# A change to a kernel

A Trainium2 kernel in Tile. Each change is traced through the code before it is run; then its result is given, and at the end why.

## The inputs

From the reference program:

~~~python
D_MODEL = 1024
BATCH = 1
SEQ = 1024
DEPTH = 1
CHUNK = 64
Q_BLOCK = 128
MAX_STREAM_OFFSET = 65536
LRU_WIDTH = D_MODEL
LRU_BLOCKS = 8
CONV_WIDTH = 4
LRU_C = 8.0
ATTN_HEADS = 8
ATTN_HEAD_DIM = D_MODEL // (2 * ATTN_HEADS)
ATTN_V_DIM = 2 * ATTN_HEAD_DIM
ATTN_QK_WIDTH = ATTN_HEADS * 2 * ATTN_HEAD_DIM
ATTN_WIDTH = ATTN_HEADS * ATTN_V_DIM
ROPE_THETA = 500000.0
ROT_DIMS = ATTN_HEAD_DIM // 4
MEM_TOKENS = 256
MEM_HEADS = 4
MEM_HEAD_DIM = 128
MEM_WIDTH = MEM_HEADS * MEM_HEAD_DIM
N_GROUPS = 4
EXPERTS_PER_GROUP = 8
N_EXPERTS = N_GROUPS * EXPERTS_PER_GROUP
TOP_K = 2
EXPERT_FF = 512
EXPERT_BLOCK = 128
IN_WIDTHS = (LRU_WIDTH, LRU_WIDTH, ATTN_QK_WIDTH, ATTN_QK_WIDTH, ATTN_WIDTH, D_MODEL, D_MODEL)
EPS = 1e-6
NEG_INF = -1e30
kernel_name = "hybrid_rglru_diffattn_hiermoe_block"
~~~

The reference program's inputs, by name, type and shape:

~~~text
x: float32 [1, 1024, 1024]
mem: float32 [1, 256, 1024]
positions: int32 [1, 1024]
norm_mix: float32 [1, 1024]
w_in: float32 [1, 1024, 7168]
conv_w: float32 [1, 4, 1024]
conv_b: float32 [1, 1024]
lru_wa: float32 [1, 8, 128, 128]
lru_ba: float32 [1, 1024]
lru_wx: float32 [1, 8, 128, 128]
lru_bx: float32 [1, 1024]
lru_lambda: float32 [1, 1024]
w_lru_o: float32 [1, 1024, 1024]
q_norm: float32 [1, 64]
k_norm: float32 [1, 64]
lambda_q1: float32 [1, 64]
lambda_k1: float32 [1, 64]
lambda_q2: float32 [1, 64]
lambda_k2: float32 [1, 64]
subln: float32 [1, 128]
w_attn_o: float32 [1, 1024, 1024]
w_out: float32 [1, 1024, 1024]
norm_cx: float32 [1, 1024]
norm_mem: float32 [1, 1024]
w_cq: float32 [1, 1024, 512]
w_ckv: float32 [1, 1024, 1024]
cq_norm: float32 [1, 128]
ck_norm: float32 [1, 128]
w_co: float32 [1, 512, 1024]
norm_ffn: float32 [1, 1024]
w_group: float32 [1, 1024, 4]
b_group: float32 [1, 4]
w_router: float32 [1, 1024, 32]
b_router: float32 [1, 32]
w_gate_up: float32 [1, 32, 1024, 1024]
w_down: float32 [1, 32, 512, 1024]
~~~

## The kernel

This version passes the check below. Parts that the changes do not touch are left out, as marked.

~~~python
import math
from contextlib import ExitStack
import numpy as np
import concourse.bass as bass
import concourse.tile as tile
from concourse import mybir
from concourse._compat import with_exitstack
from concourse.masks import make_identity
F32 = mybir.dt.float32
F32R = mybir.dt.float32r
BF = mybir.dt.bfloat16
I32 = mybir.dt.int32
AF = mybir.ActivationFunctionType
OP = mybir.AluOpType
AX = mybir.AxisListType
PSUM = bass.MemoryType.PSUM
T = 1024
D = 1024
P = 128
NB = T // P
NH = 8
NE = 32
MT = 256
CAP = 96
EPS = 1e-6
NEG = -1e30
INV_FREQ = [math.exp(float(np.float32(-math.log(500000.0)) * np.float32(i) / np.float32(8))) for i in range(8)]
LAMBDA_INIT = 0.2
C_NMIX, C_NMEM = 0, 8
C_CW = 16
C_CB, C_BA, C_BX, C_LAM = 48, 56, 64, 72
C_QN, C_KN, C_SUB, C_CQ, C_CK, C_BR = 80, 81, 82, 83, 84, 85
NVEC = 86
R_GC, R_GS, R_L = 0, 64, 128
NROW = 384
class Weights:
    def __init__(self, nc, tc, pool, pieces):
        self.nc, self.tc, self.pool, self.pieces = nc, tc, pool, pieces
        self.raw, self.hl, self.h_ins, self.dma = {}, {}, [], []
        self.flying = 0
        self.loaded = self.split = self.used = 0
        self.load_ahead, self.split_ahead = 2, 2
        self.anchor, self.want, self.last, self.floor = None, False, None, None
    def after(self, ins, to, sync=False):
        self.tc.add_manual_dep(
            ins.ins, to.ins.name,
            mybir.DependencyInfo(mybir.DependencyClass.Sync if sync else mybir.DependencyClass.NoSync,
                                 mybir.DependencyReason.DATA),
            reason="bound the run-ahead of the weight stream")
    def load(self):
        while self.loaded < min(len(self.pieces), self.split + self.load_ahead):
            i = self.loaded
            t = self.pool.tile([P, 1024], F32, tag="s", name=f"wraw{i}")
# ... lines 54 to 64 left out
    def split_one(self):
# ... lines 66 to 70 left out
        h = self.pool.tile([P, 1024], F32R, tag="s", name=f"wh{i}")
        l = self.pool.tile([P, 1024], F32R, tag="s", name=f"wl{i}")
# ... lines 73 to 77 left out
        self.hl[i] = (h, l)
        self.split += 1
        self.load()
    def prefetch(self, n):
        self.floor, self.load_ahead = self.last, n
        self.load()
    def seen(self, ins):
        self.last = ins
        if self.want:
            self.anchor, self.want = ins, False
    def tick(self, n=100):
        self.load()
        for _ in range(n):
            if self.split < min(len(self.pieces), self.used + self.split_ahead):
                self.split_one()
    def take(self, n=1):
        while self.split < self.used + n:
            self.split_one()
        r = [self.hl.pop(self.used + j) for j in range(n)]
        self.used += n
        self.want = True
        return r
@with_exitstack
def block_kernel(ctx, tc, a):
    nc = tc.nc
    NS = 51
    cp = ctx.enter_context(tc.tile_pool(name="cp", bufs=1))
    S = ctx.enter_context(tc.tile_pool(name="S", bufs=NS))
    sm = ctx.enter_context(tc.tile_pool(name="sm", bufs=4))
    GB = 0
    pb1 = ctx.enter_context(tc.tile_pool(name="pb1", bufs=4 - GB, space=PSUM))
    if GB:
        pbg = ctx.enter_context(tc.tile_pool(name="pbg", bufs=GB, space=PSUM))
    pb2 = ctx.enter_context(tc.tile_pool(name="pb2", bufs=2, space=PSUM))
    dp = ctx.enter_context(tc.tile_pool(name="dp", bufs=1, space=bass.MemoryType.DRAM))
    V, A, G, E = nc.vector, nc.scalar, nc.gpsimd, nc.tensor
    def slot(name, dt=F32, shape=(P, 1024)):
        return S.tile(list(shape), dt, tag="s", name=name)
    def bank(name, dt=F32, shape=(P, 512)):
        return pb1.tile(list(shape), dt, tag="b1", name=name)
    def bank2(name, dt=F32, shape=(P, 1024)):
        return pb2.tile(list(shape), dt, tag="b2", name=name)
    def f(x):
        return x.bitcast(F32)
    def mm3(out, lh, ll, rh, rl, start, stop):
        W.seen(E.matmul(out, lh, rh, start=start, stop=False))
        E.matmul(out, lh, rl, start=False, stop=False)
        E.matmul(out, ll, rh, start=False, stop=stop)
# ... lines 126 to 134 left out
    EARLY = [1, 4]
    for c in EARLY:
        pieces += [wcm[c], wcm[8 + c]]
    LSEQ = ("I00 I01 I02 G00 X00 G01 I10 I11 X01 G10 X02 I20 X03 I12 G11 G20 X10 I21 I22 X11 X12 G21 "
# ... lines 139 to 150 left out
    for hf in range(2):
# ... lines 152 to 159 left out
    W = Weights(nc, tc, S, pieces)
# ... lines 161 to 167 left out
    vec = cp.tile([P, NVEC], F32, name="vec")
# ... lines 169 to 172 left out
    posi = cp.tile([P, NB], I32, name="posi")
    nc.gpsimd.dma_start(posi, a["pos"])
    ident = cp.tile([P, P], F32, name="ident")
    make_identity(nc, ident)
    negh = cp.tile([P, 16], F32, name="negh")
    G.memset(negh, -0.5)
    ebase = cp.tile([P, 8], F32, name="ebase")
    G.memset(ebase, math.e)
    ones1 = cp.tile([P, 1], F32, name="ones1")
    G.memset(ones1, 1.0)
    def rstd_of(ss, n, cnt, name):
        t = sm.tile([P, 16], F32, tag="rs0", name=name + "m")
        r = sm.tile([P, 16], F32, tag="rs1", name=name + "r")
        G.tensor_scalar(t[:, :n], ss, 1.0 / cnt, EPS, op0=OP.mult, op1=OP.add)
        G.tensor_tensor(r[:, :n], t[:, :n], negh[:, :n], op=OP.pow)
        return r
    def sumsq(src, name, junk=None):
        junk = slot(name + "j", BF) if junk is None else junk
        ss = sm.tile([P, 16], F32, tag="ss", name=name + "s")
        A.activation(junk, src, AF.Square, accum_out=ss[:, 0:1])
        return ss
    def norm_rows(src, dst, name):
        ss = sumsq(src, name)
        r = rstd_of(ss[:, 0:1], 1, D, name)
        V.tensor_scalar(dst, src, r[:, 0:1], None, op0=OP.mult)
    def transposed(srcs, gain, dst_h, dst_l, name, nk=8):
        n = len(srcs) * P
        for k in range(nk):
            ps = bank(f"{name}p{k}")
            for j, s in enumerate(srcs):
                E.transpose(ps[:, j * P:(j + 1) * P], s[:, k * P:(k + 1) * P], ident)
            h, l = dst_h(k), dst_l(k)
            A.activation(h, ps[:, :n], AF.Copy, scale=gain[:, k:k + 1])
            V.scalar_tensor_tensor(l, ps[:, :n], gain[:, k:k + 1], f(h), op0=OP.mult, op1=OP.subtract)
# ... lines 207 to 215 left out
    def second_half():
        transposed(x_t[4:8], gmix, lambda k: hH[k][:, 512:], lambda k: hL[k][:, 512:], "t1b")
# ... lines 218 to 221 left out
    for _ in range(5):
# ... lines 223 to 233 left out
    MAGIC = 12582912.0
    V.tensor_scalar(kk, ang, 1.0 / (2 * math.pi), MAGIC, op0=OP.mult, op1=OP.add)
    V.tensor_scalar(kk, kk, MAGIC, None, op0=OP.subtract)
# ... lines 237 to 244 left out
    V.tensor_tensor(ab, ab, ang, op=OP.max)
# ... lines 246 to 258 left out
    neglam = cp.tile([P, 1], F32, name="neglam")
    V.tensor_sub(lam2[:, 4:5], lam2[:, 3:4], lam2[:, 2:3])
    V.tensor_scalar(neglam, lam2[:, 4:5], -LAMBDA_INIT, None, op0=OP.add)
    gq = cp.tile([P, 2], F32, name="gq")
# ... lines 263 to 266 left out
    gsub = cp.tile([P, 1], F32, name="gsub")
    V.tensor_scalar(gsub, vec[:, C_SUB:C_SUB + 1], 1.0 - LAMBDA_INIT, None, op0=OP.mult)
    qk_d = [dp.tile([2, P, T], F32, name=f"qk_d{h}") for h in range(NH)]
    v_d = [dp.tile([2, P, 2, 512], F32, name=f"v_d{i}") for i in range(NH // 2)]
    def split(src, h, l):
        A.activation(h, src, AF.Copy)
        V.tensor_tensor(l, src, f(h), op=OP.subtract)
    def tm_proj(w, half, name):
        ps = bank2(name, F32, (P, 4, 256))
        for j in range(4):
            c = slice((4 * half + j) * P, (4 * half + j) * P + P)
            for k in range(8):
                wh, wl = (x[:, (k % 4) * 256:(k % 4) * 256 + 256] for x in w[k // 4])
                mm3(ps[:, j, :], hH[k][:, c], hL[k][:, c], wh, wl, k == 0, k == 7)
            if j % 2 == 1:
                W.tick()
            if j == 1:
                yield 5.2
        return ps
    def qk_steps(h):
        w = W.take(2)
        out = [slot(f"qk{h}_{i}") for i in range(2)]
        for half in range(2):
# ... lines 290 to 293 left out
            ss = sm.tile([P, 16], F32, tag="ss", name=f"ssq{h}_{half}")
# ... lines 295 to 317 left out
    def v_steps(i):
        w = W.take(2)
        for half in range(2):
            ps = yield from tm_proj(w, half, f"pv{i}_{half}")
            vt = slot(f"v{i}_{half}", F32, (P, 2, 4, 128))
            A.activation(vt, ps.rearrange("p t (m d) -> p m t d", m=2), AF.Copy)
            for m in range(2):
                nc.sync.dma_start(v_d[i][m, :, half, :], vt[:, m].rearrange("p t d -> p (t d)"))
            yield 5.2
    def run(gen):
        for _ in gen:
            pass
# ... lines 330 to 335 left out
    NL = 0
    for kind, i in order[1:len(order) - NL]:
        run(qk_steps(i) if kind == "qk" else v_steps(i))
    tg_d = dp.tile([16, P, T], F32, name="tg_d")
    def cm_unit(w, xh, xl, ps_halves):
        wh, wl = w
        for half in range(2):
            c = slice(half * 512, half * 512 + 512)
            for k in range(8):
                kc = slice(k * P, k * P + P)
                mm3(ps_halves[half], wh[:, kc], wl[:, kc], xh[k][:, c], xl[k][:, c], k == 0, k == 7)
    lin_d = dp.tile([2 * len(EARLY), P, T], F32, name="lin_d")
    FG = 4
    def proj_steps(j, fn, scale, dst):
        w = W.take(1)[0]
        t = slot(f"tg{j}")
        for half in range(2):
            ps = pbg.tile([P, 512], F32, tag="bg", name=f"pga{j}_{half}") if GB else bank(f"pga{j}_{half}")
# ... lines 354 to 364 left out
    oT_d = dp.tile([NH, P, T], F32, name="oT_d")
# ... lines 366 to 389 left out
    CUTS = {1: [256], 2: [256], 3: [384], 4: [512], 5: [512, 256], 6: [512, 256], 7: [512, 384], 8: [512, 512]}
    wtile, wT, po = {}, {}, {}
    st_p = {}
    def scores(h, qb):
        nk = qb + 1
        n = nk * P
        st = sm.tile([P, 6], F32, tag="st", name=f"st{h}_{qb}")
# ... lines 397 to 421 left out
    def combine(h, qb):
        pp, ls, rl = st_p.pop((h, qb))
        n = (qb + 1) * P
        V.reciprocal(rl, ls)
        V.tensor_scalar(rl[:, 1:2], rl[:, 1:2], neglam, None, op0=OP.mult)
        G.tensor_scalar(pp[1][:, :n], pp[1][:, :n], rl[:, 1:2], 0.0, op0=OP.mult, op1=OP.add)
        V.scalar_tensor_tensor(pp[0][:, :n], pp[0][:, :n], rl[:, 0:1], pp[1][:, :n], op0=OP.mult, op1=OP.add)
        wtile[h, qb] = pp[0]
    def w_transpose(h, g):
        w0, w1 = wtile.pop((h, 2 * g)), wtile.pop((h, 2 * g + 1))
        res = []
        for kp in range(g + 1):
# ... lines 434 to 447 left out
            for s, c in parts:
                A.activation(th[:, s, c], ps[:, s, c], AF.Copy)
                V.tensor_tensor(tl[:, s, c], ps[:, s, c], f(th[:, s, c]), op=OP.subtract)
            res.append((th, tl))
        wT[h, g] = res
    def pv(h, g):
        if g % 2 == 0:
            po[h, g // 2] = bank(f"po{h}_{g // 2}")
        out = po[h, g // 2][:, (g % 2) * 256:(g % 2) * 256 + 256]
        vh, vl = v_hl[h]
        tiles = wT.pop((h, g))
        for kb in range(2 * g + 2):
            th, tl = tiles[kb // 2]
            mm3(out, vh[:, kb, :], vl[:, kb, :], th[:, kb % 2, :], tl[:, kb % 2, :], kb == 0, kb == 2 * g + 1)
    nrm = {}
    def norm1(h, half):
        ps = po.pop((h, half))
        t = slot(f"o{h}_{half}", F32, (P, 2, 512))
        o, sq = t[:, 0], t[:, 1]
        A.activation(o, ps, AF.Copy)
        A.activation(sq, ps, AF.Square)
        nrm[h, half] = (o, sq)
    def norm2(h, half):
        o, sq = nrm[h, half]
        pss = bank(f"pss{h}_{half}")
        for j in range(4):
            E.matmul(pss[:, j:j + 1], sq[:, j * P:(j + 1) * P], ones1, start=True, stop=True)
        ss = sm.tile([P, 16], F32, tag="ss", name=f"sso{h}_{half}")
        V.tensor_copy(ss[:, 0:4], pss[:, 0:4])
        r = rstd_of(ss[:, 0:4], 4, 128, f"ro{h}_{half}")
        nrm[h, half] = (o, r)
    def norm3(h, half):
        o, r = nrm.pop((h, half))
        pr = bank(f"pr{h}_{half}")
        for j in range(4):
            E.transpose(pr[:, j * P:(j + 1) * P], r[:, j:j + 1].to_broadcast([P, P]), ident)
        V.scalar_tensor_tensor(o, o, gsub, pr, op0=OP.mult, op1=OP.mult)
        nc.scalar.dma_start(oT_d[h][:, half * 512:half * 512 + 512], o)
    def filler():
        for kind, i in order[len(order) - NL:]:
            yield from qk_steps(i) if kind == "qk" else v_steps(i)
        for j in range(16):
            yield from proj_steps(j, AF.Tanh, 0.5, tg_d[j])
        for j in range(2 * len(EARLY)):
            yield from proj_steps(16 + j, AF.Copy, 1.0, lin_d[j])
    stream = filler()
    quota = [0.0]
    alive = [True]
    def feed(us):
        quota[0] += us
        while quota[0] > 0 and alive[0]:
            try:
                quota[0] -= next(stream)
            except StopIteration:
                alive[0] = False
    later = []
    def after(n, fn, *args):
        later.append([n, fn, args])
    def advance():
        now = [x for x in later if x[0] <= 0]
        later[:] = [x for x in later if x[0] > 0]
        for x in later:
            x[0] -= 1
        for _, fn, args in now:
            fn(*args)
    def post_T(h, g):
        w_transpose(h, g)
        after(PL, post_pv, h, g)
    def post_pv(h, g):
        pv(h, g)
        if g == 3:
            v_hl.pop(h)
        if g % 2 == 1:
            norm1(h, g // 2)
            after(N2, norm2, h, g // 2)
            after(N2 + 1, norm3, h, g // 2)
    TL, PL, N2 = (0, 1, 1)
    FEEDS = [2.5] + [1.7] * 2 + [1.3] * 5
    FEEDS = FEEDS if isinstance(FEEDS, list) else [FEEDS] * 8
    FQ = [1.2, 1.0, 1.0, 1.0, 1.0, 1.0, 1.0, 1.0]
    FV = [3, 3, 2.5, 4.5, 0.5, 2.5, 2.5, 2.5, 1.3, 2.5, 2.5, 2.5, 3.7, 2.5, 2.5, 1.3,
# ... lines 529 to 535 left out
    HL = (1, 3, 5, 5, 6, 7)
# ... lines 537 to 556 left out
    lv = cp.tile([P, 5, 8], F32, name="lv")
# ... lines 558 to 561 left out
    V.tensor_tensor(t1, t0, lam, op=OP.min)
    V.tensor_scalar(t0, t0, 0.0, None, op0=OP.max)
    G.tensor_tensor(t2_, ebase[:, 0:8], t1, op=OP.pow)
    V.tensor_scalar(t3, t2_, 2.0, None, op0=OP.add)
    V.reciprocal(t3, t3)
    V.tensor_tensor(t3, t3, t2_, op=OP.mult)
    V.tensor_tensor(t4, t3, t3, op=OP.mult)
    V.memset(t5, 1.0 / 19.0)
    for n in range(17, 0, -2):
        V.tensor_tensor(t5, t5, t4, op=OP.mult)
        V.tensor_scalar(t5, t5, 1.0 / n, None, op0=OP.add)
    V.tensor_tensor(t5, t5, t3, op=OP.mult)
    V.scalar_tensor_tensor(t5, t5, 2.0, t0, op0=OP.mult, op1=OP.add)
# ... lines 575 to 579 left out
    def memory_rows():
        memT = [[slot(f"mT{i}{p}", F32R, (P, 4, MT)) for i in range(2)] for p in range(2)]
        mrow = []
        for i in range(2):
            t = slot(f"mem{i}")
            nc.sync.dma_start(t, a["mem"][i * P:(i + 1) * P, :])
            norm_rows(t, t, f"nm{i}")
            mrow.append(t)
        transposed(mrow, vec[:, C_NMEM:C_NMEM + 8], lambda k: memT[0][k // 4][:, k % 4, :],
                   lambda k: memT[1][k // 4][:, k % 4, :], "tm")
        return memT
    K1 = math.sqrt(2.0 / math.pi)
    zr, lru = [], {}
    def lru_proj(c, i, name):
        if c in EARLY:
            t = slot(name)
            nc.sync.dma_start(t, lin_d[2 * EARLY.index(c) + i])
            return t
        ps = bank2(name)
        cm_unit(W.take()[0], hH, hL, [ps[:, 0:512], ps[:, 512:]])
        return ps
    def lru_in(c):
        ps = lru_proj(c, 0, f"pin{c}")
        xc = slot(f"xc{c}")
        cw = lambda j: vec[:, C_CW + j * 8 + c:C_CW + j * 8 + c + 1]
        A.activation(xc, ps, AF.Identity, bias=vec[:, C_CB + c:C_CB + c + 1], scale=cw(3))
        W.tick()
        yield
# ... lines 608 to 610 left out
        xH, xL = slot(f"xH{c}", F32R), slot(f"xL{c}", F32R)
        split(xc, xH, xL)
        bd = slot(f"bd{c}", F32, (P, 256))
        bhl = slot(f"bdh{c}", F32R, (P, 2, 256))
        nc.sync.dma_start(bd, a["w_bd"][c])
        split(bd, bhl[:, 0], bhl[:, 1])
        lru[c] = (xc, xH, xL, bhl)
        yield
    def lru_gate(c):
        ps = lru_proj(c, 1, f"pgt{c}")
        gl = slot(f"gl{c}")
        A.activation(gl, ps, AF.Square)
        G.tensor_scalar(gl, gl, 0.044715, 1.0, op0=OP.mult, op1=OP.add)
        zr.append(gl)
        W.tick()
        yield
        V.tensor_tensor(gl, gl, ps, op=OP.mult)
        A.activation(gl, gl, AF.Tanh, scale=K1)
        V.scalar_tensor_tensor(gl, gl, 1.0, ps, op0=OP.add, op1=OP.mult)
        yield
    def lru_scan(c):
# ... lines 632 to 634 left out
        for gi, dst in ((0, tr), (1, ti)):
            for i in range(2):
                ps = bank(f"pbd{c}_{gi}_{i}")
                cc = slice(i * 512, i * 512 + 512)
                gc = slice(gi * P, gi * P + P)
                mm3(ps, bh[:, gc], bl[:, gc], xH[:, cc], xL[:, cc], True, True)
                A.activation(dst[:, cc], ps, AF.Tanh, bias=lv[:, 2 + gi, c:c + 1], scale=0.5)
        yield
        at, q = slot(f"a{c}"), slot(f"q{c}")
        A.activation(at, tr, AF.Exp, bias=lv[:, 0, c:c + 1], scale=lv[:, 0, c:c + 1])
        A.activation(tr, tr, AF.Tanh, bias=lv[:, 1, c:c + 1], scale=lv[:, 1, c:c + 1])
        A.activation(q, at, AF.Square)
        V.scalar_tensor_tensor(tr, q, 1.0, tr, op0=OP.add, op1=OP.mult)
        A.activation(tr, tr, AF.Sqrt, scale=0.25, bias=lv[:, 4, c:c + 1])
        V.scalar_tensor_tensor(ti, ti, 1.0, xc, op0=OP.add, op1=OP.mult)
        yield
        V.tensor_tensor(ti, ti, tr, op=OP.mult)
        V.tensor_tensor_scan(q, at, ti, 0.0, op0=OP.mult, op1=OP.add)
        yield
        V.scalar_tensor_tensor(zr[c], zr[c], 0.5, q, op0=OP.mult, op1=OP.mult)
        yield
    def memory_keys():
        w = W.take(4)
        ktm = slot("ktm", F32, (P, 2, 512))
        for i in range(2):
            ps = bank(f"pmk{i}")
            c = slice(i * P, i * P + P)
            for k in range(8):
# ... lines 663 to 667 left out
            ss = sm.tile([P, 16], F32, tag="ss", name=f"ssm{i}")
# ... lines 669 to 674 left out
    def memory_keys_T(ktm):
        kh, kl = slot("mkH", F32R, (P, 4, MT)), slot("mkL", F32R, (P, 4, MT))
        for hp in range(2):
            ps = bank(f"pmkT{hp}", F32, (P, 2, MT))
            for hh in range(2):
                for i in range(2):
# ... lines 681 to 683 left out
            hs = slice(2 * hp, 2 * hp + 2)
            A.activation(kh[:, hs, :], ps, AF.Copy, scale=g)
            V.scalar_tensor_tensor(kl[:, hs, :], ps, g, f(kh[:, hs, :]), op0=OP.mult, op1=OP.subtract)
        return kh, kl
    def memory_values():
        w = W.take(4)
        vh, vl = slot("mvH", F32R, (P, 2, 512)), slot("mvL", F32R, (P, 2, 512))
        for i in range(2):
            ps = bank(f"pmv{i}")
            c = slice(i * P, i * P + P)
            for k in range(8):
                kc = slice((k % 2) * 512, (k % 2) * 512 + 512)
                mm3(ps, memT[0][k // 4][:, k % 4, c], memT[1][k // 4][:, k % 4, c], w[k // 2][0][:, kc],
                    w[k // 2][1][:, kc], k == 0, k == 7)
            split(ps, vh[:, i, :], vl[:, i, :])
            W.tick()
        return vh, vl
    OS = 2
    oH, oL, oraw = [], [], []
    def o_split():
        for h in range(NH):
# ... lines 705 to 708 left out
            if OS == 1:
                split(oraw[h], oH[h], oL[h])
                oraw[h] = None
        for c in (slice(0, 512), slice(512, 1024)):
            for h in range(NH):
                if OS == 2:
                    split(oraw[h][:, c], oH[h][:, c], oL[h][:, c])
        oraw.clear()
    gens = {"I": [lru_in(c) for c in range(8)], "G": [lru_gate(c) for c in range(8)],
            "X": [lru_scan(c) for c in range(8)]}
    W.split_ahead = 4
    for op in LSEQ:
        if op == "mr":
# ... lines 722 to 730 left out
        elif op == "s2":
            W.split_ahead = 2
        else:
            next(gens[op[0]][int(op[1])], None)
    del hH, hL, memT, ktm
    ma = []
    for j in range(8):
        w = W.take()[0]
        t = slot(f"tga{j}")
        nc.sync.dma_start(t, tg_d[j])
        ps = bank2(f"pya{j}")
        cm_unit(w, oH, oL, [ps[:, 0:512], ps[:, 512:]])
        W.tick()
        V.scalar_tensor_tensor(t, t, 1.0, ps, op0=OP.add, op1=OP.mult)
# ... lines 745 to 747 left out
    for c in range(8):
        zH.append(slot(f"zH{c}", F32R))
        zL.append(slot(f"zL{c}", F32R))
        split(zr[c], zH[c], zL[c])
    del zr
    mH, mL = [], []
    for j in range(8):
        w = W.take()[0]
        tr, m = slot(f"trb{j}"), ma[j]
        nc.sync.dma_start(tr, tg_d[8 + j])
        ps = bank2(f"pyr{j}")
        cm_unit(w, zH, zL, [ps[:, 0:512], ps[:, 512:]])
        V.scalar_tensor_tensor(tr, tr, 1.0, ps, op0=OP.add, op1=OP.mult)
        V.tensor_tensor(m, m, tr, op=OP.add)
        mH.append(slot(f"mH{j}", F32R))
        mL.append(slot(f"mL{j}", F32R))
        A.activation(mH[j], m, AF.Copy, scale=0.5)
        V.scalar_tensor_tensor(mL[j], m, 0.5, f(mH[j]), op0=OP.mult, op1=OP.subtract)
        W.tick()
        ma[j] = None
    del zH, zL, m
    HN = 2
    h3_d = dp.tile([T, D], F32, name="h3_d")
# ... lines 771 to 773 left out
    gcq = cp.tile([P, 1], F32, name="gcq")
    V.tensor_scalar(gcq, vec[:, C_CQ:C_CQ + 1], 128.0 ** -0.5, None, op0=OP.mult)
    wr = slot("wr", F32, (P, 8, 36))
    wrs = slot("wrs", F32R, (P, 8, 72))
    nc.sync.dma_start(wr, a["w_r"])
    A.activation(wrs[:, :, 0:36], wr, AF.Copy)
    V.tensor_tensor(wrs[:, :, 36:72], wr, f(wrs[:, :, 0:36]), op=OP.subtract)
    def row_norm(src, gain, name):
        t = slot(f"t{name}")
        ss = sumsq(src, name, t)
        r = rstd_of(ss[:, 0:1], 1, D, name)
        V.scalar_tensor_tensor(t, src, r[:, 0:1], gain, op0=OP.mult, op1=OP.mult)
        return t
    def pair_T(src, kp, name):
        ps = bank(name, F32, (P, 2, 256))
        for kk_ in range(2):
            k = 2 * kp + kk_
            for j in range(2):
                E.transpose(ps[:, kk_, j * P:(j + 1) * P], src[j][:, k * P:(k + 1) * P], ident)
        t = slot(name + "s", F32R, (P, 2, 2, 256))
        split(ps, t[:, 0], t[:, 1])
        return t
    hc, cq, cqT, cqr, pe_, om, h3 = {}, {}, {}, {}, {}, {}, {}
    def st_A(g):
        xn = [row_norm(x1[tb], gncx, f"n2_{tb}") for tb in (2 * g, 2 * g + 1)]
        hc[g] = [pair_T(xn, kp, f"phc{g}_{kp}") for kp in range(4)]
    def st_P(tb):
        ps = bank(f"pcq{tb}")
        c = slice((tb % 2) * P, (tb % 2) * P + P)
        for k in range(8):
# ... lines 804 to 807 left out
        qt = slot(f"cq{tb}", F32, (P, 2, 512))
        A.activation(qt[:, 0], ps, AF.Copy)
        A.activation(qt[:, 1], ps, AF.Square)
        ss = sm.tile([P, 16], F32, tag="ss", name=f"ssc{tb}")
# ... lines 812 to 816 left out
    def st_T(tb):
        qt = cq.pop(tb)
        pt = bank(f"pcqT{tb}")
        for hh in range(4):
            E.transpose(pt[:, hh * P:(hh + 1) * P], qt[:, 0, hh * P:(hh + 1) * P], ident)
        qT = slot(f"cqT{tb}", F32R, (P, 2, 512))
        A.activation(qT[:, 0], pt, AF.Copy, scale=gcq)
        V.scalar_tensor_tensor(qT[:, 1], pt, gcq, f(qT[:, 0]), op0=OP.mult, op1=OP.subtract)
        cqT[tb] = qT
    def st_S(tb):
        qT, r = cqT.pop(tb), cqr.pop(tb)
        pS = bank2(f"pmS{tb}", F32, (P, 4, MT))
        for hh in range(4):
            hc_ = slice(hh * P, hh * P + P)
            mm3(pS[:, hh, :], qT[:, 0, hc_], qT[:, 1, hc_], mkH[:, hh, :], mkL[:, hh, :], True, True)
        mx = sm.tile([P, 8], F32, tag="mmx", name=f"mmx{tb}")
        V.tensor_reduce(mx[:, 0:4], pS, axis=AX.X, op=OP.max, negate=True)
        V.tensor_tensor(mx[:, 4:8], mx[:, 0:4], r[:, 0:4], op=OP.mult)
        ls = sm.tile([P, 8], F32, tag="mls", name=f"mls{tb}")
        pe = slot(f"mp{tb}", F32, (P, 4, MT))
        for hh in range(4):
            A.activation(pe[:, hh, :], pS[:, hh, :], AF.Exp, bias=mx[:, 4 + hh:5 + hh], scale=r[:, hh:hh + 1],
                         accum_out=ls[:, hh:hh + 1])
        V.reciprocal(ls[:, 4:8], ls[:, 0:4])
# ... lines 841 to 843 left out
    def st_O(g, heads):
        for hh in heads:
            ps = bank(f"ppT{g}_{hh}", F32, (P, 2, 256))
            for kb in range(2):
                for j in range(2):
                    E.transpose(ps[:, kb, j * P:(j + 1) * P], pe_[2 * g + j][:, hh, kb * P:(kb + 1) * P], ident)
            t = slot(f"pT{g}_{hh}", F32R, (P, 2, 2, 256))
            split(ps, t[:, 0], t[:, 1])
            pmT[g, hh] = t
        pe_done[g] = pe_done.get(g, 0) + len(heads)
        if pe_done[g] == 4:
            del pe_[2 * g], pe_[2 * g + 1]
    def st_M(g, hp):
        ps = bank(f"pmo{g}_{hp}", F32, (P, 2, 256))
        for i in range(2):
            hh = 2 * hp + i
            t = pmT.pop((g, hh))
            vc = slice(hh * P, hh * P + P)
            for kb in range(2):
                mm3(ps[:, i, :], mvH[:, kb, vc], mvL[:, kb, vc], t[:, 0, kb, :], t[:, 1, kb, :], kb == 0, kb == 1)
        t = slot(f"om{g}_{hp}", F32R, (P, 2, 2, 256))
        split(ps, t[:, 0], t[:, 1])
        om.setdefault(g, {})[hp] = t
    def st_C(tb):
        if tb >= NB - HN:
            ps = [bank(f"pco{tb}_{hf}") for hf in range(2)]
        else:
            both = bank2(f"pco{tb}")
            ps = [both[:, 0:512], both[:, 512:]]
        c = slice((tb % 2) * P, (tb % 2) * P + P)
        for hf in range(2):
            oc = slice(hf * 512, hf * 512 + 512)
            for hh in range(4):
                t = om[tb // 2][hh // 2]
                mm3(ps[hf], t[:, 0, hh % 2, c], t[:, 1, hh % 2, c], wco[hh][0][:, oc], wco[hh][1][:, oc],
                    hh == 0, hh == 3)
        W.tick()
        return ps if tb >= NB - HN else [both]
    def st_N(tb, ps):
        x, t = x1[tb], slot(f"n3_{tb}")
        ss = sm.tile([P, 16], F32, tag="ss", name=f"n3_{tb}s")
# ... lines 885 to 890 left out
        if n == 2:
            m, r = (sm.tile([P, 16], F32, tag=f"rs{i}", name=f"n3_{tb}r{i}") for i in range(2))
# ... lines 893 to 903 left out
    def st_R(tb):
        src = h3.pop(tb)
        c = slice((tb % 2) * P, (tb % 2) * P + P)
        for kq in range(2):
            ps = bank(f"ph3T{tb}_{kq}", F32, (P, 4, P))
            for kk_ in range(4):
                k = 4 * kq + kk_
                E.transpose(ps[:, kk_, :], src[:, k * P:(k + 1) * P], ident)
            if tb % 2 == 0:
                h3T[tb // 2, kq] = [slot(f"h3T{tb}_{kq}_{i}", F32R, (P, 4, 256)) for i in range(2)]
            t = h3T[tb // 2, kq]
            split(ps, t[0][:, :, c], t[1][:, :, c])
    def st_L(g):
        pl = bank(f"plog{g}", F32, (P, 256))[0:72]
        for k in range(8):
            t = h3T[g, k // 4]
            for i in range(2):
                W.last = E.matmul(pl, wrs[:, k, :], t[i][:, k % 4, :], start=k + i == 0, stop=k + i == 8)
            if k % 4 == 3:
                del h3T[g, k // 4]
        lgT[g] = slot(f"lgT{g}", F32, (P, 256))[0:72]
        A.activation(lgT[g], pl, AF.Identity, bias=vec[0:72, C_BR:C_BR + 1])
    def st_l(g):
        src = lgT.pop(g)
        pt = bank(f"plgT{g}", F32, (P, 2, 36))
        for j in range(2):
            W.last = E.matmul(pt[:, j, :], src[:, j * P:(j + 1) * P], id2, start=True, stop=True)
        V.tensor_copy(lg[:, 2 * g:2 * g + 2, :], pt)
    rpool = {}
    def rt(name, *shape, dt=F32):
        n = math.prod(shape)
        if dt not in rpool or rpool[dt][1] + n > 1024:
            rpool[dt] = [slot(name, dt), 0]
        t, o = rpool[dt]
        rpool[dt][1] = o + n
        v = t[:, o:o + n]
        if len(shape) > 1:
            names = "abcd"[:len(shape)]
            v = v.rearrange(f"p ({' '.join(names)}) -> p {' '.join(names)}", **dict(zip(names, shape)))
        return v
    im99 = rt("im99", 8)
    G.iota(im99, pattern=[[1, 8]], base=-99, channel_multiplier=0, allow_small_or_imprecise_dtypes=True)
    slots = rt("slots", CAP)
    G.iota(slots, pattern=[[1, CAP]], base=0, channel_multiplier=0, allow_small_or_imprecise_dtypes=True)
    dcode = rt("dcode", 2, NB)
    G.iota(dcode, pattern=[[0, 2], [P, NB]], base=-2 * T, channel_multiplier=1, allow_small_or_imprecise_dtypes=True)
    jp = slot("jp")[:, 0:P]
    G.iota(jp, pattern=[[1, 128]], base=0, channel_multiplier=-1, allow_small_or_imprecise_dtypes=True)
    tri = cp.tile([P, 128], BF, name="tri")
    V.tensor_scalar(tri, jp, 0.0, None, op0=OP.is_gt)
    del jp
    onesb = cp.tile([P, 128], BF, name="onesb")
    V.memset(onesb, 1.0)
    ohf = rt("ohf", 2, NB, 32)
    mb = cp.tile([P, NB, 32], BF, name="mb")
# ... lines 959 to 961 left out
    ewh = sm.tile([P, 2, NB], F32R, name="ewh", bufs=1)
# ... lines 963 to 965 left out
    def st_route(b0, n2):
# ... lines 967 to 969 left out
        def tt(*shape):
            n = math.prod(shape)
            v = tmp[:, off[0]:off[0] + n]
            off[0] += n
            names = "abcd"[:len(shape)]
            return v.rearrange(f"p ({' '.join(names)}) -> p {' '.join(names)}", **dict(zip(names, shape)))
        def b3(ap, n):
            return ap[:, :, None].to_broadcast([P, n2, n])
        def first_hot(v, mxv, n):
            e, mn = tt(n2, n), tt(n2)
            iv = im99[:, None, 0:n].to_broadcast([P, n2, n])
            V.tensor_tensor(e, v, b3(mxv, n), op=OP.is_equal)
            V.tensor_tensor(e, e, iv, op=OP.mult)
            V.tensor_reduce(mn, e, axis=AX.X, op=OP.min)
            V.tensor_tensor(e, iv, b3(mn, n), op=OP.is_equal)
            return e
        gm, gd, sg, gval = tt(n2), tt(n2, 4), tt(n2), tt(n2)
        gl_ = lg[:, bs, 0:4]
        V.tensor_reduce(gm, gl_, axis=AX.X, op=OP.max)
        V.tensor_tensor(gd, gl_, b3(gm, 4), op=OP.subtract)
# ... lines 990 to 996 left out
        V.tensor_reduce(m1, el, axis=AX.X, op=OP.max)
        oh1 = first_hot(el, m1, 8)
        V.scalar_tensor_tensor(el, oh1, NEG, el, op0=OP.mult, op1=OP.add)
        V.tensor_reduce(m2, el, axis=AX.X, op=OP.max)
# ... lines 1001 to 1006 left out
        yield
        prk = bank(f"prk{b0}", F32, (P, n2, 32))
        for t in range(b0):
            E.matmul(prk, onesb, mb[:, t:t + 1, :].to_broadcast([P, n2, 32]), start=t == 0, stop=False)
# ... lines 1011 to 1014 left out
        V.tensor_reduce(sg, gd, axis=AX.X, op=OP.add)
        V.reciprocal(gval, sg)
        V.tensor_tensor(m2, m2, m1, op=OP.subtract)
        A.activation(m2, m2, AF.Exp)
        V.tensor_scalar(dn, m2, 1.0, None, op0=OP.add)
        V.reciprocal(dn, dn)
        V.tensor_tensor(ew[:, 0, bs], dn, gval, op=OP.mult)
        V.tensor_tensor(ew[:, 1, bs], ew[:, 0, bs], m2, op=OP.mult)
        V.tensor_copy(ewh[:, :, bs], ew[:, :, bs])
        V.tensor_tensor(ewl[:, :, bs], ew[:, :, bs], f(ewh[:, :, bs]), op=OP.subtract)
        va = rt(f"vals{b0}", 2, n2, 3, 32, dt=F32R)
        oh = rt(f"ohs{b0}", 2, n2, CAP, dt=F32R)
        def value(i, c):
            V.tensor_tensor(va[:, :, :, i, :], ohf[:, :, bs], c[:, :, bs, None].to_broadcast([P, 2, n2, 32]),
                            op=OP.mult)
        value(0, dcode)
        rtmp = tt(2, n2, 32)
        for k in range(2):
            V.tensor_tensor(rtmp[:, k], ohf[:, k, bs], prk, op=OP.mult)
        V.tensor_reduce(rk[:, :, bs], rtmp, axis=AX.X, op=OP.add)
        for k in range(2):
            V.tensor_tensor(oh[:, k], slots[:, None, :].to_broadcast([P, n2, CAP]),
                            rk[:, k, bs, None].to_broadcast([P, n2, CAP]), op=OP.is_equal)
        value(1, f(ewh))
        value(2, ewl)
        coded.append([(oh[:, k, t, :], va[:, k, t]) for k in range(2) for t in range(n2)])
        yield
    AS = [3,7]
    x1 = []
    for tb in range(NB):
        t = slot(f"x1_{tb}")
        nc.sync.dma_start(t, a["x"][tb * P:(tb + 1) * P, :])
        x1.append(t)
    for hf in range(2):
        w = W.take(4)
        for tb in range(NB):
            ps = bank(f"pwo{hf}_{tb}")
            c = slice(tb * P, tb * P + P)
            for k in range(8):
                kc = slice((k % 2) * 512, (k % 2) * 512 + 512)
                mm3(ps, mH[k][:, c], mL[k][:, c], w[k // 2][0][:, kc], w[k // 2][1][:, kc], k == 0, k == 7)
            oc = slice(hf * 512, hf * 512 + 512)
            V.tensor_tensor(x1[tb][:, oc], x1[tb][:, oc], ps, op=OP.add)
            W.tick()
            if hf == 1 and tb in AS:
                st_A(AS.index(tb))
    del mH, mL, w
    wcq, wco = W.take(4), None
    NG_ = NB // 2
    PF = 12,20,28,36,41
    SEQ = ("P0 T0 P1 T1 S0 S1 P2 P3 O00 O01 O02 T2 O03 T3 M00 M01 C0 A2 S2 S3 N0 C1 N1 P4 O10 O11 P5 "
           "O12 O13 T5 M10 M11 T4 A3 S5 R0 C2 R1 L0 S4 l0 r0 C3 N2 N3 P6 O20 O21 P7 T6 O22 O23 M21 f0 "
           "f1 T7 S6 M20 q0 R2 S7 R3 O30 L1 C4 O32 N4 l1 r1 R4 O33 O31 C5 N5 f2 M31 M30 f3 C6 N6 R5 "
           "L2 C7 N7 R6 f4 l2 R7 q1 L3 l3 r2 q2 ")
    done = set()
    routes = [st_route(0, 2), st_route(2, 2), st_route(4, 4)]
    pco = {}
    for op in SEQ.split():
        kind, n = op[0], int(op[1])
        if kind == "P":
            st_P(n)
            if n == NB - 1:
                wcq = None
        elif kind == "T":
            st_T(n)
        elif kind == "S":
            st_S(n)
        elif kind == "A":
            st_A(n)
        elif kind == "O":
            st_O(n, (int(op[2]),))
        elif kind == "M":
            st_M(n, int(op[2]))
        elif kind == "C":
            if wco is None:
                wco = W.take(4)
                W.split_ahead = 0
            pco[n] = st_C(n)
            if n % 2 == 1 and n - 1 in done or n % 2 == 0 and n + 1 in done:
                del om[n // 2]
            done.add(n)
        elif kind == "N":
            st_N(n, pco.pop(n))
        elif kind == "R":
            st_R(n)
        elif kind == "L":
            st_L(n)
        elif kind == "l":
            st_l(n)
        elif kind == "w":
            for _ in range(n):
                W.split_one()
        elif kind == "f":
            W.prefetch(PF[n])
        else:
            last = W.last
            next(routes[n])
    del wco, gffn, gncx, mkH, mkL, mvH, mvL, om, pco
    def b3(ap, n):
        return ap[:, :, None].to_broadcast([P, NB, n])
    pTi, pTw = bank("pTi", F32, (P, 32))[0:CAP], bank("pTw", F32, (P, 2, 32))[0:CAP]
    todo = [(x, w) for g in coded[:-1] for w in (0, 1) for x in g] + [(x, w) for w in (0, 1) for x in coded[-1]]
    for n, ((o, v), w) in enumerate(todo):
        W.last = E.matmul(pTw if w else pTi, o, v[:, 1:3, :] if w else v[:, 0, :], start=n in (0, len(coded[0])),
                          stop=n in (len(todo) - 1, len(todo) - 1 - len(coded[-1])))
        if n == 0:
            W.after(W.last, last)
    del coded
    def table(code, parts, w_, ix):
        V.tensor_scalar(ix, code, 2.0 * T, None, op0=OP.add)
        V.tensor_copy(w_, parts[:, 0])
        V.tensor_tensor(w_, w_, parts[:, 1], op=OP.add)
    wts = cp.tile([P, 32], F32, name="wts")[0:CAP]
    idx = cp.tile([P, 32], I32, name="idx")[0:CAP]
    table(pTi, pTw, wts, idx)
    xe = slot("xe")[0:CAP]
    G.memset(xe, 0.0)
    def gather(xe, tok):
        G.indirect_dma_start(out=xe, out_offset=None, in_=h3_d[:, :],
                             in_offset=bass.IndirectOffsetOnAxis(ap=tok, axis=0),
                             bounds_check=T - 1, oob_is_err=False)
    def ex_prep(n, xe):
        xh, xl = slot(f"xeh{n}", F32R, (P, 8, P))[:, :, 0:CAP], slot(f"xel{n}", F32R, (P, 8, P))[:, :, 0:CAP]
        for hf in range(2):
            ps = bank(f"pxe{n}_{hf}", F32, (P, 4, P))[:, :, 0:CAP]
            for k in range(4):
                kk_ = hf * 4 + k
                W.after(E.transpose(ps[:, k, :], xe[:, kk_ * P:(kk_ + 1) * P], ident[0:CAP, 0:CAP]), W.last)
            with tc.high_priority(offset=300):
                split(ps, xh[:, hf * 4:hf * 4 + 4, :], xl[:, hf * 4:hf * 4 + 4, :])
        return xh, xl
    def ex_gu(n, x, take, mid):
        pgu = bank2(f"pgu{n}")[0:CAP]
        for k in range(8):
            wh, wl = take()
            for hf in range(2):
                c = slice(hf * 512, hf * 512 + 512)
                mm3(pgu[:, c], x[0][:, k, :], x[1][:, k, :], wh[:, c], wl[:, c], k == 0, k == 7)
            mid(k)
        th = slot(f"th{n}", F32, (P, 512))[0:CAP]
        with tc.high_priority(offset=300):
            A.activation(th, pgu[:, 0:512], AF.Silu)
            V.tensor_tensor(th, th, pgu[:, 512:], op=OP.mult)
        return th
    def ex_at(n, th):
        pa = bank(f"pa{n}", F32, (P, 4, P))[:, :, 0:CAP]
        for k in range(4):
            E.transpose(pa[:, k, :], th[:, k * P:(k + 1) * P], ident[0:CAP, 0:CAP])
        ah = slot(f"ah{n}", F32R, (P, 2, 4, P))[:, :, :, 0:CAP]
        with tc.high_priority(offset=300):
            split(pa, ah[:, 0], ah[:, 1])
        return ah
    def ex_down(n, ah, take, wcol, dest, mid=lambda k: None):
        py = [bank(f"py{n}_{hf}")[0:CAP] for hf in range(2)]
        for k in range(4):
            mid(k)
            wh, wl = take()
            for hf in range(2):
                c = slice(hf * 512, hf * 512 + 512)
                mm3(py[hf], ah[:, 0, k, :], ah[:, 1, k, :], wh[:, c], wl[:, c], k == 0, k == 3)
        y = slot(f"y{n}")[0:CAP]
        with tc.high_priority(offset=300):
            for hf in range(2):
                A.activation(y[:, hf * 512:hf * 512 + 512], py[hf], AF.Copy, scale=wcol)
        G.indirect_dma_start(out=a["out"][:, :], out_offset=bass.IndirectOffsetOnAxis(ap=dest, axis=0),
                             in_=y, in_offset=None, bounds_check=T - 1, oob_is_err=False, compute_op=OP.add)
    def take_static():
        r = W.take()[0]
        W.tick()
        return r
    W.flying = 4
    W.split_ahead, W.load_ahead = 3,37
    gather(xe, idx[:, 0:1])
    nblk, xend, xst, one32 = (lgf[:, i * 32:(i + 1) * 32] for i in range(4))
    nmi = cp.tile([P, 1], I32, name="nmi")
    def more_blocks():
        pcn = bank("pcnt", F32, (P, 32))
        for t in range(NB):
            m = E.matmul(pcn, onesb, mb[:, t, :], start=t == 0, stop=t == NB - 1)
            if t == 0:
                W.after(m, W.last)
        V.tensor_scalar(nblk, pcn, float(CAP), None, op0=OP.is_gt)
        for j in range(2, (T - 1) // CAP + 1):
            V.scalar_tensor_tensor(nblk, pcn, float(CAP * j), nblk, op0=OP.is_gt, op1=OP.add)
        V.memset(one32, 1.0)
        V.tensor_tensor_scan(xend, one32, nblk, 0.0, op0=OP.mult, op1=OP.add)
        V.tensor_tensor(xst, xend, nblk, op=OP.subtract)
        V.tensor_copy(nmi, xend[:, 31:32])
    for _ in range(4):
        W.split_one()
    x = [ex_prep("0", xe)]
    gather(xe, idx[:, 1:2])
    th, ah = None, None
    LK = 2
    def last_at(k):
        if k == LK:
            ahs.append(ex_at(str(NE - 1), ths.pop(0)))
    for e in range(NE + 1):
        def mid(k):
            if k == 2 and e > 0:
                ahs.append(ex_at(str(e - 1), ths.pop(0)))
            if k == 4 and e + 1 < NE:
                xs_.append(ex_prep(str(e + 1), xe))
                if e + 2 < NE:
                    gather(xe, idx[:, e + 2:e + 3])
        if e == 0:
            ths, ahs, xs_ = [], [], x
        if e < NE:
            ths.append(ex_gu(str(e), xs_.pop(0), take_static, mid))
        if e > 0:
            ex_down(str(e - 1), ahs.pop(0), take_static, wts[:, e - 1:e], idx[:, e - 1:e],
                    last_at if e == NE - 1 else lambda k: None)
        if e == 1:
            more_blocks()
    bno, eb, xs1 = rt("bno", 1), rt("eb", 4), rt("xs1", 1)
    ebi = cp.tile([P, 1], I32, name="ebi")
    V.memset(bno, 0.0)
    n_more = nc.values_load(nmi[0:1, 0:1], min_val=0, max_val=2 * T // CAP)
    with tc.For_i(0, n_more, 1):
        ohe, tmp = rt("ohe", 32), rt("otmp", 32)
        V.tensor_scalar(tmp, xst, bno, None, op0=OP.is_le)
        V.scalar_tensor_tensor(ohe, xend, bno, tmp, op0=OP.is_gt, op1=OP.mult)
        V.tensor_tensor(tmp, ohe, xst, op=OP.mult)
# ... lines 1238 to 1241 left out
        V.tensor_scalar(eb[:, 2:3], eb[:, 0:1], bno, -1.0, op0=OP.subtract, op1=OP.add)
        V.tensor_scalar(eb[:, 2:3], eb[:, 2:3], float(CAP), None, op0=OP.mult)
        V.tensor_scalar(bno, bno, 1.0, None, op0=OP.add)
        pr_, mt = rt("opr", 2, NB, 32), rt("omt", 2, NB)
        for k in range(2):
            V.tensor_tensor(pr_[:, k], ohf[:, k], ohe[:, None, :].to_broadcast([P, NB, 32]), op=OP.mult)
        V.tensor_reduce(mt, pr_, axis=AX.X, op=OP.add)
# ... lines 1249 to 1254 left out
        V.tensor_copy(v4[:, :, :, 3], ewl)
        pt = bank("pTabx", F32, (P, 4))[0:CAP]
        for k in range(2):
            o = slot(f"ohx{k}", F32R, (P, NB, P))[:, :, 0:CAP]
            V.tensor_tensor(o, slots[:, None, :].to_broadcast([P, NB, CAP]), b3(mt[:, k], CAP), op=OP.is_equal)
            for t in range(NB):
                E.matmul(pt, o[:, t, :], v4[:, k, t, :], start=k + t == 0, stop=k * NB + t == 15)
        wx = rt("wx", 1)[0:CAP]
        idxx = cp.tile([P, 1], I32, name="idxx")[0:CAP]
        table(pt[:, 0:1], pt[:, 1:3].rearrange("p (a b) -> p a b", b=1), wx, idxx)
        G.memset(xe, 0.0)
        gather(xe, idxx)
        er = nc.values_load(ebi[0:1, 0:1], engines=[mybir.EngineType.SP], min_val=0, max_val=NE - 1)
        srcs = [("w_gu", k) for k in range(8)] + [("w_dn", k) for k in range(4)]
        ring = [(slot(f"xr{i}"), slot(f"xh{i}", F32R), slot(f"xl{i}", F32R)) for i in range(3)]
        def take_dyn():
            nm, k = srcs.pop(0)
            raw, h, l = ring[len(srcs) % 3]
            nc.sync.dma_start(raw, a[nm][bass.ds(er, 1), k * P:(k + 1) * P, :].rearrange("o p d -> (o p) d"))
            split(raw, h, l)
            return h, l
        th = ex_gu("x", ex_prep("x", xe), take_dyn, lambda k: None)
        ex_down("x", ex_at("x", th), take_dyn, wx, idxx)
def _layout(i):
    import numpy as np
    g = {k: np.asarray(v) for k, v in i.items()}
    w = g["w_in"][0]
    def cm(m):
        n = m.shape[1] // 128
        return np.ascontiguousarray(m.reshape(8, 128, n, 128).transpose(2, 1, 0, 3)).reshape(n, 128, 1024)
    def tm(m, c):
        kk, n, r = m.shape[0] // 128, m.shape[1] // c, 1024 // c
        x = m.reshape(kk // r, r, 128, n, c).transpose(3, 0, 2, 1, 4)
        return np.ascontiguousarray(x).reshape(n, kk // r, 128, 1024)
    def col(v):
        return v.reshape(-1, 128).T
    lru_in, gate, q, k, v, g_lru, g_attn = np.split(w, 7, axis=1)
    qk = np.stack([q.reshape(1024, 8, 128), k.reshape(1024, 8, 128)], axis=2).reshape(1024, 2048)
    vec = np.concatenate([
        col(g["norm_mix"][0]), col(g["norm_mem"][0]), col(g["conv_w"][0].reshape(-1)),
        col(g["conv_b"][0]), col(g["lru_ba"][0]), col(g["lru_bx"][0]), col(g["lru_lambda"][0]),
        np.tile(g["q_norm"][0], 2)[:, None], np.tile(g["k_norm"][0], 2)[:, None],
# ... lines 1297 to 1314 left out
def kernel(**inputs):
# ... lines 1316 to 1319 left out
    for name, v in _layout(inputs).items():
        arrays[f"in_{name}"] = v
        aps[name] = nc.dram_tensor(f"in_{name}", v.shape, mybir.dt.from_np(v.dtype), kind="ExternalInput").ap()
    aps["out"] = nc.dram_tensor("out", (T, D), F32, kind="ExternalOutput").ap()
# ... lines 1324 to 1328 left out
~~~

## The check

Each version is built for the chip and then run in the instruction-level simulator with its race detector on. The run must end, and the outputs must be finite and agree with the reference within bounds. A version can fail by a data race, a semaphore race, a deadlock, NaN or inf, wrong values, a read of memory that it has not written, or a refusal by the build. The simulator fills memory that was never written with NaN and refuses most reads of bytes that still belong to an earlier tile. Tile gives a tile its slot at its first write; tiles of one tag take their slots in the order in which the code first writes them, while other ready work may be reordered; a deadlock over slots is found when the kernel is built. The race detector takes semaphore waits and drains, with what follows from them, as order. Queue order serves between TensorE's matmuls and transposes, except in the row-tile case below; on another engine it does not order a compute instruction's write after an earlier compute instruction's read, whatever the distance. It also counts as data races, when nothing orders them, two engines on one PSUM bank and 32-partition quadrant, reads included; two matmuls from different row tiles of one tiling mode into one bank and quadrant; and two Pool instructions in which different Q7 cores both read or both write the same 16 partitions, the cores being counted from each operand's start partition. A wait on an engine's compute instruction covers its earlier compute instructions. Most reads of SBUF or PSUM bytes last written under another tensor's name are refused, padding included.

## Change 1, to the kernel above

~~~diff
--- before.py
+++ after.py
@@ -1133,18 +1133,25 @@
         G.indirect_dma_start(out=xe, out_offset=None, in_=h3_d[:, :],
                              in_offset=bass.IndirectOffsetOnAxis(ap=tok, axis=0),
                              bounds_check=T - 1, oob_is_err=False)
+    xparts = [[slot(f"xe{x}{i}", F32R, (P, 8, P)) for x in "hl"] for i in range(2)]
+    aparts = [slot(f"ah{i}", F32R, (P, 2, 4, P)) for i in range(2)]
+    for t in xparts[0] + xparts[1]:
+        G.memset(f(t[:, :, CAP:P]), 0.0)
+    for t in aparts:
+        G.memset(f(t[:, :, :, CAP:P]), 0.0)
     def ex_prep(n, xe):
-        xh, xl = slot(f"xeh{n}", F32R, (P, 8, P))[:, :, 0:CAP], slot(f"xel{n}", F32R, (P, 8, P))[:, :, 0:CAP]
+        xh, xl = xparts[0]
+        xparts.reverse()
         for hf in range(2):
             ps = bank(f"pxe{n}_{hf}", F32, (P, 4, P))[:, :, 0:CAP]
             for k in range(4):
                 kk_ = hf * 4 + k
                 W.after(E.transpose(ps[:, k, :], xe[:, kk_ * P:(kk_ + 1) * P], ident[0:CAP, 0:CAP]), W.last)
             with tc.high_priority(offset=300):
-                split(ps, xh[:, hf * 4:hf * 4 + 4, :], xl[:, hf * 4:hf * 4 + 4, :])
+                split(ps, xh[:, hf * 4:hf * 4 + 4, 0:CAP], xl[:, hf * 4:hf * 4 + 4, 0:CAP])
         return xh, xl
     def ex_gu(n, x, take, mid):
-        pgu = bank2(f"pgu{n}")[0:CAP]
+        pgu = bank2(f"pgu{n}")
         for k in range(8):
             wh, wl = take()
             for hf in range(2):
@@ -1153,19 +1160,20 @@
             mid(k)
         th = slot(f"th{n}", F32, (P, 512))[0:CAP]
         with tc.high_priority(offset=300):
-            A.activation(th, pgu[:, 0:512], AF.Silu)
-            V.tensor_tensor(th, th, pgu[:, 512:], op=OP.mult)
+            A.activation(th, pgu[0:CAP, 0:512], AF.Silu)
+            V.tensor_tensor(th, th, pgu[0:CAP, 512:], op=OP.mult)
         return th
     def ex_at(n, th):
         pa = bank(f"pa{n}", F32, (P, 4, P))[:, :, 0:CAP]
         for k in range(4):
             E.transpose(pa[:, k, :], th[:, k * P:(k + 1) * P], ident[0:CAP, 0:CAP])
-        ah = slot(f"ah{n}", F32R, (P, 2, 4, P))[:, :, :, 0:CAP]
+        ah = aparts[0]
+        aparts.reverse()
         with tc.high_priority(offset=300):
-            split(pa, ah[:, 0], ah[:, 1])
+            split(pa, ah[:, 0, :, 0:CAP], ah[:, 1, :, 0:CAP])
         return ah
     def ex_down(n, ah, take, wcol, dest, mid=lambda k: None):
-        py = [bank(f"py{n}_{hf}")[0:CAP] for hf in range(2)]
+        py = [bank(f"py{n}_{hf}") for hf in range(2)]
         for k in range(4):
             mid(k)
             wh, wl = take()
@@ -1175,7 +1183,7 @@
         y = slot(f"y{n}")[0:CAP]
         with tc.high_priority(offset=300):
             for hf in range(2):
-                A.activation(y[:, hf * 512:hf * 512 + 512], py[hf], AF.Copy, scale=wcol)
+                A.activation(y[:, hf * 512:hf * 512 + 512], py[hf][0:CAP], AF.Copy, scale=wcol)
         G.indirect_dma_start(out=a["out"][:, :], out_offset=bass.IndirectOffsetOnAxis(ap=dest, axis=0),
                              in_=y, in_offset=None, bounds_check=T - 1, oob_is_err=False, compute_op=OP.add)
     def take_static():
~~~

### Trace

**Step 1. The hunks in order.**
- Before `ex_prep`: four new F32R tiles `xeh0, xel0, xeh1, xel1` of (P, 8, P) and two `ah0, ah1` of (P, 2, 4, P), all of tag "s" (NS = 51, 4 KiB per partition each). Six Pool memsets zero columns CAP..P, i.e. 96..127.
- `ex_prep`: takes `xparts[0]`, reverses the list, splits into columns 0:CAP and returns the full tiles.
- `ex_gu`: `pgu` covers all 128 partitions; Silu and the multiply read `pgu[0:CAP, ...]`.
- `ex_at`: takes `aparts[0]`, reverses, writes columns 0:CAP.
- `ex_down`: `py` covers 128 partitions; the copy reads `py[hf][0:CAP]`.

**Step 2. Matmul shapes.** `mm3(pgu[:, c], x[0][:, k, :], x[1][:, k, :], wh[:, c], wl[:, c], ...)` now has lhsT [128, 128], rhs [128, 512] and output [128, 512]. For hf = 0 and 1 that is one 2 KiB bank each, 512 fp32. In `ex_down`, `ah[:, 0, k, :]` is [128, 128] and `py[hf]` is [128, 512]. Stationary width 128 is the full array, and start k == 0, stop k == 7 (3 for down) are unchanged. The output begins at partition 0 and covers four quadrants; 96 rows covered three. The shapes agree.

**Step 3. Who writes the padding?** Columns 96..127 of `xeh0` are read by all eight k. The writer is `G.memset(f(t[:, :, CAP:P]), 0.0)`, covering every k for all four x tiles; `G.memset(f(t[:, :, :, CAP:P]), 0.0)` covers both parts and all four k of each `ah`. Do later writers touch these columns? `split(ps, xh[:, hf*4:hf*4+4, 0:CAP], ...)` and `split(pa, ah[:, 0, :, 0:CAP], ...)` stop at 95. The tiles are never reallocated, so the zeros stay under the same name. Output rows 96..127 are zero and unread. No NaN and no foreign byte enters here.

**Step 4. Operand legality.** The memsets go to SBUF on Pool, whose PSUM ban is not involved. `f` bitcasts F32R to F32, same size, start 96 × 4 = 384 bytes, aligned. `split` reads PSUM [128, 4, 96] against an SBUF view of [128, 4, 96]. `pgu[0:CAP, 512:]` has 96 partitions, as `th` has; `py[hf][0:CAP]` matches `y` and `wcol`. The V multiply takes one PSUM input. Would the F32 view of a zero, later read as F32R, be refused? The Trainium skill does not say; zero has the same bits in both forms. No printed line supports a refusal, though a little doubt remains.

**Step 5. Alternation.** Prep 0 writes pair 0 and reverses; prep 1, in gu(0) at k == 4, writes pair 1; gu(0) goes on reading pair 0 for k = 5..7. Prep 2, in gu(1) at k == 4, writes pair 0, whose last readers are the matmuls of gu(0). Middle: prep 16 writes pair 0, gu(15) reads pair 1. Last: prep 31 writes pair 1 while gu(30) reads pair 0. `aparts`: ah(e-1) is made in gu(e) at k == 2 and read in the following `ex_down`; ah(e) is made one trip later in the other tile. Is a write over old reads ordered? It is the same tile, so the tracked write-after-read makes A and V wait for TensorE. `high_priority` changes preference only. The buffer choice closes.

**Step 6. The dynamic loop.** Inside `For_i` the body is traced once, so every trip uses one x pair and one ah tile. The writes come before the reads in the trip, and the back edge is a full barrier. The zeros were written outside the loop and no line inside writes columns 96..127. `ring` needs nine slots, but all static weights are consumed by then; the six tiles leave ample room.

**Step 7. Slots at the start.** Could six permanent tiles jam tag "s"? `prefetch(PF[4])` sets 41 raw pieces ahead, with `W.split_ahead = 0` leaving no pair unused. Held: 41 raw, `xe` 1, one F32 slot of `rt` (in the printed lines im99 8 + slots 96 + dcode 16 + ohf 512 = 632 floats), six new: 49. The first `split_one` takes h0 and l0: 51, then raw 0 is free: 50. h1 makes 51 and l1 finds none. Can something free a slot? Pair 0 is used by gu(0), k = 0, which needs x(0); that prep now writes tiles already holding slots, through PSUM only, from `xe`, gathered earlier. Thus this later work is ready, runs, and releases h0 and l0: 49 held with h1, and l1 makes 50. raw 1 leaves: 49; h2, l2 make 51, raw 2 leaves: 50; h3 makes 51, l3 waits for pair 1, equally consumable. The margin is thin: one further live slot would make h0 51 and block l0 for good. Lines 959 to 969, partly left out, may hold such tiles; that is not guessed.

**Step 8. Slots in the steady state.** `W.load_ahead` 37: raw 37 + `xe` + one + six = 45, so six remain. In gu(e), k = 5, a new pair meets the current one and two pending: 8, nominally 53. The current and pending pairs of k = 5..7 need only x(e) and `pgu`, so they run and release. At the crossing into `ex_down(e-1)` the pending pairs need ah(e-1), whose `th` was placed earlier, and two `py` banks: no later slot. At the end of `ex_down`, pending gu(e+1) pairs need x(e+1), prepared already. `th` and `y` are one each: 45 + 2 + 1 + 1 = 49. The old code, at 39 + 8 + 2 + 2 + 1 = 52, needed the same early consumption, so the count is consistent with it passing.

**Step 9. PSUM and Pool.** Tag counts stay (4 × 1 bank, 2 × 2 banks) and reads of `pgu`/`py` follow the matmuls through tile dependencies; two live tiles share no bank. The six memsets begin at partition 0, so each Q7 core keeps its own 16 partitions; the following gather writes `xe`, a different tile. Matmuls read the memset bytes as tracked tile accesses and so wait on Pool. No unordered pair appears.

**Step 10. Weighing.** Values, shapes and ordering close. The riskiest new access is the full-width read `x[0][:, k, :]`, closed by the memset of `t[:, :, CAP:P]`. The remaining danger is a slot deadlock at the first four splits, where the printed count just fits because x(0) no longer needs a slot. The forecast is a pass, with a deadlock at build as the main alternative.

Verdict before the run: it passes the check (chance of passing: 68 in 100).

### Result

The version deadlocked.

~~~text
DeadlockException: Deadlock detected!
Tile wl96_12338 (needed by I-12340, InstTensorTensor from kernel.py::77) is waiting for a slot of tag 's' of pool 'S' (bufs=51); all of that tag's slots are held by ah0_12325, ah1_12326, im99_10032, ohs4_12271, wh96_12337, wraw100_11628, wraw101_11630, wraw102_11632, wraw103_11634, wraw104_11636, wraw105_11638, wraw106_11640, wraw107_11642, wraw108_11644, wraw109_11646, wraw110_11648, wraw111_11650, wraw112_11652, wraw113_11654, wraw114_11656, wraw115_11658, wraw116_11955, wraw117_11957, wraw118_11959, wraw119_11961, wraw120_11963, wraw121_11965, wraw122_11967, wraw123_11969, wraw124_12003, wr [cut]
If the tiles on a line above must be live at the same time, raise bufs= for their tag or give some of them another tag.
  line 1332, in kernel: with tile.TileContext(nc, schedule_with_timeline_sim=True) as tc:
~~~

## Trying a fix

Step 7 found this jam: ohs4, an F32R rt tile, is its "one further live slot". With 41 raws, xe, im99 and six padded tiles that makes 50; wh96 takes 51 and wl96 finds none. The printed list is cut, so the full tally is likely.

~~~diff
--- before.py
+++ after.py
@@ -1062,5 +1062,5 @@
     wcq, wco = W.take(4), None
     NG_ = NB // 2
-    PF = 12,20,28,36,41
+    PF = 12,20,28,36,36
     SEQ = ("P0 T0 P1 T1 S0 S1 P2 P3 O00 O01 O02 T2 O03 T3 M00 M01 C0 A2 S2 S3 N0 C1 N1 P4 O10 O11 P5 "
            "O12 O13 T5 M10 M11 T4 A3 S5 R0 C2 R1 L0 S4 l0 r0 C3 N2 N3 P6 O20 O21 P7 T6 O22 O23 M21 f0 "
@@ -1192,5 +1192,5 @@
         return r
     W.flying = 4
-    W.split_ahead, W.load_ahead = 3,37
+    W.split_ahead, W.load_ahead = 3,31
     gather(xe, idx[:, 0:1])
     nblk, xend, xst, one32 = (lgf[:, i * 32:(i + 1) * 32] for i in range(4))
~~~

Nine standing tiles and 36 raws hold 45 slots; the fourth split peaks at 9 + 33 + 8 = 50, so it needs no early release. Later 9 + 31 + 8, with one `th` and one `y`, gives 50 of 51. The padded tiles stay. Risks are left-out ordering edges in `load`, another tile hidden by the cut, and an unseen objection to the F32 memset of F32R padding; a pass remains more likely. Chance of passing: 77 in 100.

The patched version passed the check.

The run confirms that the shortage at wl96 was the only fault the check met; it does not separate the two edits, and the patched version was not run on a chip. The patch cures the shortage and keeps the padded tiles. It gives up run-ahead: 36 raw pieces for 41, then 31 for 37. With `f3` already at 36, `f4` loads nothing more. "Step 7 found this jam" is too strong: that step named the condition but counted 49.

## Why change 1 failed

The deciding rules are that a tile takes its slot at its first write and that tiles of one tag are first written in code order; both are in the check's statement, and the message names tiles that hold the slots. The x and ah tiles used to take slots only after the first four splits, so 44 slots were held before the first pair, and 44 + 2 fitted. The early memsets took that room. The message lists `ohs4`, the last F32R tile that `rpool[dt] = [slot(name, dt), 0]` stored, as still held; the printed lines do not settle which later use holds it.

On a chip. The build stops while the instructions are being ordered, so no program exists and nothing reaches a chip.

The trace in hindsight. Step 7 went wrong. It asked the right question but counted "one F32 slot of `rt`", as if the rt pools held only F32, and reached 49 instead of 50. The printed line `oh = rt(f"ohs{b0}", 2, n2, CAP, dt=F32R)` shows a second pool. For the last route, `va` takes 2·4·3·32 = 768 and `oh` 2·4·96 = 768; they do not share 1024, so `oh` has its own slot, which the message lists as held.

The step even stated that one more live slot "would make h0 51 and block l0 for good", then looked for it only in omitted lines. Its sequel, with h1 placed, l1 waiting and pair 0 consumed, never happens: pair 0 is never complete.

Step 8 repeats the omission: 45 should be 46, leaving five slots, and the old code's base of 39 should be 40. Calling that count consistent with the old pass rested on the same short sum. Step 10 repeats the error: "the printed count just fits" is false, since `ohs4`, which the message lists as held, makes it 50 before h0. Step 5 misplaces the last ah tile, which `last_at` makes inside `ex_down` of expert 30 and not one trip later; the two tiles still alternate, so this had no part in the failure.

To carry over. When temporary tiles of a shared tag become permanent ones written before a prefetched stream drains, add up every live slot at the first new allocation, including those of each dtype in a helper's pool that later code still uses, and check that the first item's complete set fits, and each later one after only the releases that can come before it.
